# A change to a kernel

A Trainium2 kernel in raw Bass. Each change is traced through the code before it is run; then its result is given, and at the end why.

## The inputs

From the reference program:

~~~python
D_MODEL = 1024
BATCH = 1
SEQ = 512
DEPTH = 1
D_RNN = D_MODEL
RG_HEADS = 4
RG_BLOCK = D_RNN // RG_HEADS
RG_C = 8.0
CONV4_WIDTH = 4
D_CONV = D_MODEL
CONV3_WIDTH = 3
D_FF = ((8 * D_MODEL + 3 * 256 - 1) // (3 * 256)) * 256
PLE_DIM = 256
EPS = 1e-6
IN_SPLITS = (D_RNN, D_RNN, D_CONV, D_CONV, D_CONV, D_MODEL, D_MODEL)
W_IN = sum(IN_SPLITS)
IN_OFFSETS = tuple(int(v) for v in np.cumsum(IN_SPLITS)[:-1])
NEG_INF = -1e30
FORCE_SCORE = 1e9
ROPE_THETA = 500000.0
Q_BLOCK = 128
A_HEADS = 8
A_KV_HEADS = 2
A_HEAD_DIM = 64
A_ROPE_DIM = A_HEAD_DIM // 4
CMP_LEN = 32
CMP_STRIDE = 16
CMP_HIDDEN = 256
SLC_LEN = 64
SLC_TOPK = 16
WINDOW = 512
A_WIDTH = A_HEADS * A_HEAD_DIM
A_KV_WIDTH = A_KV_HEADS * A_HEAD_DIM
B_HEADS = 8
Q_LORA = 256
KV_LORA = 128
B_NOPE = 64
B_ROPE = 32
B_V = 64
B_QK = B_NOPE + B_ROPE
B_WIDTH = B_HEADS * B_V
MIX_WIDTH = A_WIDTH + B_WIDTH
IN_WIDTH = sum(IN_SIZES)
P_HEADS = 8
N_KEYS = 128
N_EXPERTS = N_KEYS * N_KEYS
P_KEY_DIM = 256
P_TOPK = 16
def setup_inputs(seed=0):
    out = dict(first_inputs(seed))
    for name, value in second_inputs(seed + 1).items():
        if name != "x":
            out[name + "_2"] = value
    return out
def setup_inputs(seed=0):
    import zlib
    import numpy as np
    out = dict(_drawn_inputs(seed))
    spreads = {}
    factors = {'b_rg_r': 8.0,
     'b_rg_i': 8.0,
     'g_ple': 6.576,
     'norm1_gain_2': 3.051,
     'nsa_q_gain_2': 8.0,
     'nsa_kc_gain_2': 8.0,
     'nsa_ks_gain_2': 8.0,
     'nsa_kw_gain_2': 8.0,
     'mla_q_lora_gain_2': 5.869,
     'mla_kv_lora_gain_2': 5.195,
     'mla_q_gain_2': 6.182,
     'mla_k_gain_2': 5.782,
     'out_gain_a_2': 5.44,
     'out_gain_b_2': 5.339,
     'norm2_gain_2': 8.0,
     'peer_w_q_2': 5.312,
     'peer_sub_keys_2': 5.328,
     'peer_u_2': 5.869,
     'peer_v_2': 5.294}
    for name, (base, spread) in spreads.items():
        noise = np.random.default_rng([zlib.crc32(name.encode()), seed]).standard_normal(out[name].shape)
        drawn = base * np.exp(spread * noise) if base else spread * noise
        out[name] = __import__('jax').numpy.asarray(drawn.astype(out[name].dtype))
    for name, factor in factors.items():
        out[name] = (out[name] * factor).astype(out[name].dtype)
    return out
~~~

## The kernel

This version passes the check below. Parts that the changes do not touch are left out, as marked.

~~~python
from contextlib import ExitStack
import numpy as np
import concourse.bass as bass
from concourse import mybir
ALU = mybir.AluOpType
ACT = mybir.ActivationFunctionType
F32 = mybir.dt.float32
BF16 = mybir.dt.bfloat16
F16 = mybir.dt.float16
F32R = mybir.dt.float32r
AX_X = mybir.AxisListType.X
P = 128
T = 512
D = 1024
DC = D // P
EPS = 1e-6
HEADS_RG = 4
RG_C = 8.0
FF = 2816
FC = FF // P
A_H, A_G, A_D = 8, 2, 64
A_R = A_H // A_G
A_ROT = 16
CMP_LEN, CMP_STRIDE = 32, 16
N_CMP = (T - CMP_LEN) // CMP_STRIDE + 1
B_H, B_NOPE, B_ROPE, B_V = 8, 64, 32, 64
B_QK = B_NOPE + B_ROPE
Q_LORA = 256
TT = T // P
VW = 2 * A_G * A_D + 3 * A_H
# ... lines 31 to 33 left out
E_H, E_K, N_KEYS = 8, 16, 128
# ... lines 35 to 39 left out
PICKS = E_H * E_K
RARE_TILE = TT - 1
# ... lines 42 to 44 left out
ROW_SLOTS = 8
AMONG_DOTS, EARLY_DOTS, SPREAD_DOTS = 50, 58, 8
TILE_ORDER = [RARE_TILE] + list(range(RARE_TILE))
# ... lines 48 to 57 left out
X_LOADS = 4
RING = 4
UNIT = FC // 2 * P
PAR = {}
def _columns():
    at = 0
# ... lines 64 to 71 left out
U_BLOCK = 0
U_OUT = U_BLOCK + HEADS_RG * 16
# ... lines 74 to 78 left out
U_PLE = U_DOWN2 + DC
U_GATE = U_PLE + 2
U_END1 = U_GATE + DC
U_IN2 = U_END1
U_TOK = U_IN2 + 14
# ... lines 84 to 88 left out
U_WQ = U_OUT2 + DC
U_KEYS = U_WQ + 2 * E_H
# ... lines 91 to 94 left out
    at = 0
# ... lines 96 to 101 left out
N_SPLIT = U_TOK + 2
SPLIT = UNIT
# ... lines 104 to 108 left out
SQ_RING = 4
# ... lines 110 to 113 left out
RG_UNIT = 6
Z_BANKS = 7
# ... lines 116 to 141 left out
class Order:
    def __init__(self, eng, sem):
        self.eng, self.sem, self.base, self.n, self.per = eng, sem, 0, 0, 0
# ... lines 145 to 149 left out
        self.start, self.per = self.base + self.n, per
# ... lines 151 to 154 left out
def build(nc, xT_in, par_in, pT_in, cst_in, stream, pos_in, u_in, v_in, rows_in, out, dense, gelu):
    with ExitStack() as ctx:
        def sb(name, shape, dt=F32, c=ctx):
            return c.enter_context(nc.sbuf_tensor(name, shape, dt))
        def sem(name):
            return ctx.enter_context(nc.semaphore(name))
        ps = ctx.enter_context(nc.psum_tensor("ps", [P, 8, T], F32))
        ring = sb("ring", [P, RING, UNIT])
        par = sb("par", [P, N_PAR])
        cst = sb("cst", [P, N_CST])
        ones = cst[:, 0:P]
# ... lines 166 to 177 left out
        spl = sb("spl", [P, 2, 2, SPLIT], F32R)
# ... lines 179 to 181 left out
        hh = sb("hh", [P, DC, T], F32R)
        hl = sb("hl", [P, DC, T], F32R)
# ... lines 184 to 193 left out
        sp = sb("sp", [P, 6, DC], c=mix)
# ... lines 195 to 229 left out
        vtok = sb("vtok", [P, TT, VW], c=two)
# ... lines 231 to 233 left out
        kz = sb("kz", [P, 2 * A_G, T], c=two)
        kcz = sb("kcz", [P, A_G, N_CMP], c=two)
        pre = ExitStack()
        kcd = sb("kcd", [P, 4, T], c=pre)
        blk = sb("blk", [P, 2, CMP_LEN // 2, A_G * N_CMP], c=pre)
# ... lines 239 to 248 stand in the diff
        rt = sb("rt", [P, 2, 2, T], c=pre)
        ih = sb("ih", [P, DC, T], F32R, c=pre)
        pre.close()
        il = [part[:, k, :] for part, n in ((il0, 4), (il1, 2), (il2, 2)) for k in range(n)]
        mean_in, mean_both, eps_both, both_sq = (cols[:, k, :] for k in range(4))
# ... lines 254 to 263 left out
        qp = sb("qp", [P, 2 * E_H, T], c=queries)
# ... lines 265 to 268 left out
        hu = sb("hu", [P, DC, T], F32R, c=raw)
        lu = sb("lu", [P, DC, T], F32R, c=raw)
# ... lines 271 to 274 left out
        qs = sb("qs", [P, 4, T], c=qs_mem)
# ... lines 276 to 320 left out
        qp_evac, ssq_sqrt, sk_done, sk_evac, rs_ready = (
            sem(v) for v in ("qp_evac", "ssq_sqrt", "sk_done", "sk_evac", "rs_ready"))
# ... lines 323 to 328 left out
        wt_high, wt_low = sem("wt_high"), sem("wt_low")
        wh_ready, wl_ready, qs_used, qs_sum, ssq_sum = (
            sem(v) for v in ("wh_ready", "wl_ready", "qs_used", "qs_sum", "ssq_sum"))
# ... lines 332 to 335 left out
        w_ready = [sem(f"w_ready{s}") for s in range(RING)]
        unit_done = sem("unit_done")
# ... lines 338 to 342 left out
        row_cast, row_ready, raw_high, raw_low = sem("row_cast"), sem("row_ready"), sem("raw_high"), sem("raw_low")
# ... lines 344 to 348 left out
        z_evac, xc_ready, rg_ready, rg_evac = sem("z_evac"), sem("xc_ready"), sem("rg_ready"), sem("rg_evac")
        th_ready, m2_ready, mlt_ready, a_ready = sem("th_ready"), sem("m2_ready"), sem("mlt_ready"), sem("a_ready")
        chunk_done, sp_exp, sp_ready, sp_abs = sem("chunk_done"), sem("sp_exp"), sem("sp_ready"), sem("sp_abs")
# ... lines 352 to 362 left out
        def cc(name, rows=P):
# ... lines 364 to 371 left out
        def root_of(n, qt):
            g, kind, at = GROUPS[n]
            col = (R_MQ + at * TT if kind == "mla" else R_Q + (at * A_G + g) * TT) + qt
            return rr[:, col:col + 1]
        def one_at(k):
# ... lines 377 to 382 stand in the diff
            sp_.dma_start(par[:, :], par_in).then_inc(loaded, 16)
            for k in range(X_LOADS):
                part = slice(k * DC // X_LOADS, (k + 1) * DC // X_LOADS)
                sp_.dma_start(x[:, part, :], xT_in[:, part, :]).then_inc(x_loaded[k], 16)
                if k == 0:
                    sp_.dma_start(cst[:, :], cst_in).then_inc(loaded, 16)
            for s in range(RING):
                sp_.dma_start(ring[:, s, :], stream[s, :, :]).then_inc(w_ready[s], 16)
            def unit_load(i, s):
                sp_.wait_ge(unit_done, i * RING + (s + 1))
                sp_.dma_start(ring[:, s, :], stream[bass.ds(i * RING + (RING + s), 1), :, :]
                              .rearrange("a p n -> p (a n)")).then_inc(w_ready[s], 16)
# ... lines 395 to 402 left out
            for u in range(N_UNITS // RING * RING, N_UNITS):
                sp_.wait_ge(unit_done, u - RING + 1)
                sp_.dma_start(ring[:, u % RING, :], stream[u, :, :]).then_inc(w_ready[u % RING], 16)
            sp_.sem_inc(lo_done, RING)
            def u_load(i, j):
                sp_.wait_ge(lo_done, i * RING + (j + 1))
                unit = u_in[bass.ds(i * RING + j, 1), :, :]
                sp_.dma_start(ring[:, j, 0:D], unit.rearrange("a p n -> p (a n)")).then_inc(w_ready[j], 16)
            def v_load(i, j):
                sp_.wait_ge(lo_done, i * RING + (N_KEYS + j + 1))
                unit = v_in[bass.ds(i * RING + j, 1), :, :]
                sp_.dma_start(ring[:, j, 0:D], unit.rearrange("a p n -> p (a n)")).then_inc(w_ready[j], 16)
# ... lines 415 to 430 left out
            for j in range(RING):
                sp_.wait_ge(unit_done, U_EXP - RING + j + 1)
# ... lines 433 to 473 left out
            for c in range(DC):
                sp_.wait_ge(y_add, c + 1)
                sp_.dma_start(out[:, (c + 4) % DC, :], x[:, (c + 4) % DC, :]).then_inc(out_done, 16)
            sp_.wait_ge(out_done, 16 * DC)
        @block.tensor
# ... lines 479 to 486 stand in the diff
                for k in range(kn):
                    if ready is not None:
                        pe.wait_ge(ready[0], ready[1] + k + 1)
                    for part, rhs in ((0, high), (0, low), (1, high)):
                        m = pe.matmul(ps[:, bank, :], w[:, part, k0 + k * n:k0 + k * n + P], rhs(k),
                                      start=first and k == 0 and part == 0 and rhs is high,
                                      stop=last and k == kn - 1 and part == 1)
                return m
            def x_chunk(bank, u, i=None, per=0, ready=None, at=0, w=None, rows=(hh, hl)):
                pe.wait_ge(wt_low, at + u + 1 if i is None else i * per + (u + 1))
                return split_products(bank, spl[:, u % 2, :, :] if w is None else w, 0, DC, P, lambda k: rows[0][:, k, :],
                                      lambda k: rows[1][:, k, :], True, True, ready)
# ... lines 499 to 503 left out
            def added_column(n):
                pe.wait_ge(col_add, (COLUMNS.index(n) + 1) * (DC - 1))
                rows = (sq7 if n == 7 else sq1)[:, SQ_RING, :]
                for t in range(TT):
                    m = pe.matmul(ps[:, 7, t:t + 1], rows[:, t * P:(t + 1) * P], ones[:, 0:1], start=True, stop=True)
                m.then_inc(col_used, 1)
            def row(n):
                at = COLUMNS.index(n)
                pe.wait_ge(col_inverse, at + 1)
                for t in range(TT):
                    m = pe.matmul(ps[:, 7, t * P:(t + 1) * P], rn[:, 0, t:t + 1].to_broadcast([P, P]), cc("ident"),
                                  start=True, stop=True)
                m.then_inc(row_cast, 1)
            def residual(u, c, at, ready=None):
                pe.wait_ge(x_add, X_BASE[u] + c + 1)
                pe.wait_ge(wt_low, at + c + 1)
                split_products(3 + c % 4, spl[:, c % 2, :, :], 0, DC, P, lambda k: hh[:, k, :], lambda k: hl[:, k, :],
                               True, True, ready).then_inc(unit_done, 1)
            def mixed(c, k0, k1, ready=None):
                if k0 == 0:
                    if c < 4:
                        pe.wait_ge(z_evac, HEADS_RG * 14 + c + 4)
                    else:
                        pe.wait_ge(x_add, X_BASE[U_OUT] + c + 1)
                    pe.wait_ge(wt_low, U_OUT + c + 1)
                return split_products(3 + c % 4, w4[:, :, :] if c == 2 else spl[:, c % 2, :, :], k0 * P, k1 - k0, P, lambda k: mixh[(k0 + k) // 4][:, (k0 + k) % 4, :],
                                      lambda k: mixl[:, k0 + k, :], k0 == 0, k1 == DC, ready)
            def feed(c, u, i=None):
                j = c % 2
                pe.wait_ge(gate_scaled, i * 2 + (c + 1) if i is not None else c + 1)
                x_chunk(2 * j, u, i, 4, (raw_low, 0) if c == 0 else None).then_inc(unit_done, 1)
                if c == 0:
                    added_column(1)
                pe.wait_ge(ff_mul, i * 2 + (c + 1) if i is not None else c + 1)
                x_chunk(2 * j + 1, u + 1, i, 4).then_inc(unit_done, 1)
            def down(half, base, c, i=None):
                at = 0 if i is None else i * 4
                pe.wait_ge(x_add, at + (X_BASE[U_DOWN] + half * DC + c + 1))
                pe.wait_ge(wt_low, at + (base + c + 1))
                if c == 0:
# ... lines 544 to 546 left out
                    m = split_products(3, spl[:, 0, :, :], (FH - 1) * P, 1, P, lambda _: acth[:, FH - 1, :],
                                       lambda _: actl[:, FH - 1, :], False, True)
                else:
                    m = split_products(3 + c % 4, spl[:, c % 2, :, :], 0, FH, P, lambda k: acth[:, k, :],
                                       lambda k: actl[:, k, :], True, True)
                m.then_inc(unit_done, 1)
            pe.wait_ge(loaded, 32)
            added_column(0)
            row(0)
            def recurrence(i):
                for g in range(2):
# ... lines 558 to 565 stand in the diff
                for k in range(k0, len(Z_ORDER)):
# ... lines 567 to 572 stand in the diff
            pe.wait_ge(z_evac, 2)
            for k in range(DC):
                pe.wait_ge(hl_ready, k + 1)
                for u in range(2):
                    if k == 0:
                        pe.wait_ge(wt_low, u + 1)
                    m = split_products(u, spl[:, u, :, :], k * P, 1, P, lambda _: hh[:, k, :], lambda _: hl[:, k, :],
                                       k == 0, k == DC - 1)
                    if k == DC - 1:
                        m.then_inc(unit_done, 1)
# ... lines 583 to 593 stand in the diff
            with pe.Fori(0, FH // 2) as i:
                for j in range(2):
                    feed(1 + j, U_FF + 2 + 2 * j, i)
            pe.wait_ge(ff_act, 2 + FH - 1)
            pe.wait_ge(ff_mul, 2 + FH)
# ... lines 599 to 602 left out
            with pe.Fori(0, FH // 2) as i:
# ... lines 604 to 612 left out
            for g in range(2):
                w = need(U_PLE + g)
                for j in range(4):
                    if g:
                        pe.wait_ge(ple_evac, j + 1)
                    for kk in range(2):
                        m = pe.matmul(ps[:, j, :], w[:, (2 * j + kk) * P:(2 * j + kk + 1) * P], pT[:, kk, :],
                                      start=kk == 0, stop=kk == 1)
                m.then_inc(unit_done, 1)
                if g == 0:
                    added_column(2)
            for c in range(DC):
                if c < 4:
                    pe.wait_ge(ple_evac, 5 + c)
                else:
                    pe.wait_ge(x_add, X_BASE[U_GATE] + c - 3)
                x_chunk(c % 4, U_GATE + c, ready=(raw_low, DC) if c == 0 else None).then_inc(unit_done, 1)
# ... lines 630 to 636 stand in the diff
                if n >= 3:
                    pe.wait_ge(in_evac, n - 2)
                return n % 3
            def made(m, out, units=1):
                m.then_inc(out_ready if _ready(out)[0] == "out_ready" else unit_done, 1 if _ready(out)[0] == "out_ready" else units)
# ... lines 642 to 644 left out
            def sums(out, col, pattern, n):
# ... lines 646 to 664 left out
            def cast(ready, parts):
                n = casts[0]
                casts[0] += 1
                pe.wait_ge(inverse_done, ready)
# ... lines 669 to 676 left out
            def enter(c):
                pe.wait_ge(wt_low, U_IN2 + c + 1)
                made(in_products(into(("in", c)), c, 0, DC), ("in", c))
            def enter_first(k0, k1):
                for c in range(2):
                    if k0 == 0:
                        pe.wait_ge(x_add, X_BASE[U_GATE] + 5 + c)
                        pe.wait_ge(wt_low, U_IN2 + c + 1)
# ... lines 685 to 706 left out
            pe.wait_ge(x_add, X_BASE[U_GATE] + 7)
# ... lines 708 to 732 left out
                enter(12 + r)
            pe.wait_ge(wt_low, U_TOK + 2)
            for t in range(TT):
                bank = into(("tok", t))
                for h in range(2):
# ... lines 738 to 744 stand in the diff
                    r = 2 + t
                    sums(("in", IN_Q + r), S_Q + r * A_G * TT, pair, A_G)
                    turn_of(f"q{r}", qk[:, r, :], "rot_a")
            def later_sums(n):
                out = SQUARES[n]
                if out[0] == "qn":
                    sums(out, S_QN + out[1] * 2 * TT, pair, 2)
                elif out[0] == "qr":
# ... lines 753 to 756 left out
            for j in range(4):
                bank = into(("qn", j))
# ... lines 759 to 764 left out
            for j in range(2):
                bank = into(("qr", j))
# ... lines 767 to 772 left out
            for j in range(4):
                bank = into(("kn", j))
# ... lines 775 to 778 left out
            for t in range(TT):
                bank = into(("vm", t))
# ... lines 781 to 783 left out
            for j in range(4):
                kv, m_ = divmod(j, 2)
                bank = into(("cmp", j))
                pe.wait_ge(blk_ready, kv + 1)
                for h in range(2):
# ... lines 789 to 792 left out
                    m.then_inc(unit_done, 1)
            w = need(U_CMP2)
            bank = into(("kc", 0))
# ... lines 796 to 799 left out
            bank = into(("vc", 0))
# ... lines 801 to 875 left out
                if u > TT:
                    output((u - TT - 1) // TT, (u - TT - 1) % TT)
                if u < GN * TT:
                    turn(u // TT, u % TT)
            norm(5)
# ... lines 881 to 916 stand in the diff
            for c in range(DC):
                for rows in (hh, hl):
                    m = pe.matmul(xt[:, c * P:(c + 1) * P], rows[:, c, TD:T].bitcast(F32), cc("ident"),
                                  start=rows is hh, stop=rows is hl)
            m.then_inc(xt_done, 1)
            def dense_products(bank, w, k0, kn, high, low, first, last):
                for k in range(kn):
                    for part, rhs in ((0, high), (0, low), (1, high)):
                        m = pe.matmul(ps[:, bank, 0:TD], w[:, part, k0 + k * P:k0 + (k + 1) * P], rhs(k),
                                      start=first and k == 0 and part == 0 and rhs is high,
# ... lines 927 to 993 left out
        def _(eng):
            def high_of(n, c):
                eng.wait_ge(hn_ready, HN_AT[n] + c + 1)
                eng.activation(hh[:, c, :], hnt[:, c % 2, :], ACT.Copy).then_inc(hh_ready, 1)
# ... lines 998 to 1002 left out
            def rms(n, width=D):
                eng.wait_ge(ss_ready, n - 4)
                eng.wait_ge(hn_ready, HN_AT[n])
                eng.activation(rstd[:, :], ps[:, 7, :], ACT.Sqrt, scale=1.0 / width, bias=pc("eps")).then_inc(rms_ready, 1)
            def square_of(n, c):
# ... lines 1008 to 1010 left out
                dst = (sq7 if n == 7 else sq1)[:, (c - 1) % SQ_RING, :] if c else ps[:, 7, :]
                eng.activation(dst, x[:, c, :], ACT.Square).then_inc(col_sq, 1)
            def column_root(n):
                at = COLUMNS.index(n)
                eng.wait_ge(col_used, at + 1)
                eng.activation(rn[:, 0, :], ps[:, 7, 0:TT], ACT.Sqrt, scale=1.0 / D, bias=pc("eps")).then_inc(col_root, 1)
            def row_copy(n):
                eng.wait_ge(row_cast, COLUMNS.index(n) + 1)
                eng.activation(rstd[:, :], ps[:, 7, :], ACT.Copy).then_inc(row_ready, 1)
            def raw_parts(n, added, g, high):
                for c in range(DC):
                    eng.wait_ge(x_add, added + c + 1)
# ... lines 1023 to 1029 stand in the diff
            eng.wait_ge(sp_abs, 1)
            eng.activation(sp[:, 1, :], sp[:, 0, :], ACT.Exp, scale=-1.0).then_inc(sp_exp, 1)
            eng.activation(rn[:, 1, 1:2], zero[:, :], ACT.Sqrt)
            for c in range(DC):
                if c % (DC // X_LOADS) == 0:
                    eng.wait_ge(x_loaded[c * X_LOADS // DC], 16)
# ... lines 1036 to 1039 left out
            def z(i, k, func, dst, **kw):
                eng.wait_ge(unit_done, i * 16 + (Z_UNIT[k] + 1))
                eng.activation(dst, ps[:, k % Z_BANKS, :], func, **kw).then_inc(z_evac, 1)
            def mix_parts(n, ready):
                eng.wait_ge(chunk_done, ready)
                eng.activation(mixh[n // 4][:, n % 4, :], merged[:, n, :], ACT.Copy).then_inc(mix_high, 1)
            def head(i, first=False):
                for k, (name, a) in enumerate(Z_ORDER):
                    if k == 6:
                        for g, (dst, b) in enumerate(((r_g, "b_r"), (i_g, "b_i"))):
                            for o in range(2):
                                if o:
# ... lines 1052 to 1060 stand in the diff
                            eng.activation(th[:, o, :], r_g[:, o, :], ACT.Tanh, scale=sp[:, 4, one_at(i * 2 + o)])\
                                .then_inc(th_ready, 1)
                        for o in range(2):
                            eng.activation(a_t[:, o, :], r_g[:, o, :], ACT.Exp, scale=sp[:, 5, one_at(i * 2 + o)])\
                                .then_inc(a_ready, 1)
                        for o in range(2):
# ... lines 1067 to 1086 left out
            def feed(c, u, at, i=None):
                j = c % 2
                eng.wait_ge(gate_scaled, i * 2 + (2 + c + 1) if i is not None else 2 + c + 1)
                eng.activation(sg[:, j, :], sg[:, j, :], ACT.Silu).then_inc(silu_done, 1)
                eng.wait_ge(ff_mul, i * 2 + (2 + c + 1) if i is not None else 2 + c + 1)
# ... lines 1092 to 1104 left out
            for g in range(2):
                eng.wait_ge(unit_done, U_PLE + g + 1)
# ... lines 1107 to 1111 left out
            for c in range(DC):
                eng.wait_ge(gate_root, c + 1)
                eng.activation(ps[:, c % 4, :], ps[:, c % 4, :], ACT.Sigmoid).then_inc(gate_done, 1)
                eng.wait_ge(x_add, X_BASE[U_GATE] + c + 1)
                eng.activation(ih[:, c, :], x[:, c, :], ACT.Copy, scale=pc("norm1", at=c)).then_inc(in_high, 1)
                if c > 2:
                    eng.wait_ge(in_add, 2 * (c - 2))
                for k in range(2):
                    dst = sq3[:, 2 * k + (c - 1) % 2, :] if c else ps[:, 7 - k, :]
                    eng.activation(dst, x[:, c, :], ACT.Square, scale=pc("g_final", at=c) if k else 1.0).then_inc(in_sq, 1)
# ... lines 1122 to 1133 left out
            for o, (kind, j) in enumerate(OUTPUTS):
                name, v = _ready((kind, j))
                eng.wait_ge(out_ready if name == "out_ready" else unit_done, v)
# ... lines 1137 to 1165 left out
                elif kind in ("qn", "kn"):
                    for a in range(2):
                        rows = slice(a * B_NOPE, (a + 1) * B_NOPE)
# ... lines 1169 to 1189 left out
            eng.activation(rr[0:A_G * N_CMP, R_KC:R_KC + 1], ps[0:A_G * N_CMP, 3, S_KC:S_KC + 1], ACT.Sqrt, scale=1.0 / A_D,
                           bias=par[0:A_G * N_CMP, PAR["eps"]:PAR["eps"] + 1]).then_inc(root_done, 1)
# ... lines 1192 to 1223 left out
            for half in range(2):
                if half:
                    rms(6, B_H * B_V)
                for c in range(4 * half, 4 * half + 4):
                    eng.wait_ge(hn_ready, HN_AT[5] + c + 1)
                    eng.activation(hh[:, c, :], oall[:, c, :], ACT.Copy).then_inc(out_high, 1)
            raw_parts(7, X_BASE[U_OUT2] + 4, "norm2", hu)
            column_root(7)
            for c in range(2 * E_H):
# ... lines 1233 to 1237 left out
                eng.wait_ge(unit_done, U_WQ + c + 1)
                eng.activation(qp[:, c, :], ps[:, c % 4, :], ACT.Copy).then_inc(qp_evac, 1)
                if c >= 4:
                    eng.wait_ge(qs_used, c // 2 - 1)
                eng.activation(qs[:, c % 4, :], ps[:, c % 4, :], ACT.Square).then_inc(qp_evac, 1)
            def high(e, j):
                eng.wait_ge(w_ready[j % RING], e * (16 // RING) + (16 * (U_EXP // RING + 1) - j % RING * (16 // RING)))
                eng.wait_ge(e_done, e + 1)
                eng.activation(spl[:, j % 2, 0, 0:D], ring[:, j % RING, 0:D], ACT.Copy).then_inc(hi_done, 1)
            eng.sem_inc(e_done, 2)
            eng.wait_ge(unit_done, U_KEYS)
# ... lines 1249 to 1255 left out
            for t in TILE_ORDER:
                for b in range(4):
                    eng.wait_ge(sk_done, n + 1)
                    for j in range(2):
                        h = 2 * b + j
                        eng.activation(s_sb[:, t, 2 * h:2 * h + 2, :].rearrange("p a n -> p (a n)"),
                                       ps[:, n % 4, j * 256:(j + 1) * 256], ACT.Copy,
                                       scale=ssq[:, 0, t * E_H + h:t * E_H + h + 1]).then_inc(sk_evac, 1)
                    n += 1
            eng.wait_ge(sk_evac, 2 * 4 * TT)
            eng.sem_inc(gelu_done, 4)
# ... lines 1267 to 1281 left out
            for j in range(4):
                eng.sem_inc(gelu_saved[j], 16)
            for k in range(2):
                eng.sem_inc(g_stored[k], 16)
# ... lines 1286 to 1323 left out
        def _(dve):
            step = Order(dve, dve_order)
            def pair_sum(h):
                dve.wait_ge(qp_evac, 4 * h + 4)
                dve.tensor_tensor(qs[:, 2 * h % 4, :], qs[:, 2 * h % 4, :], qs[:, (2 * h + 1) % 4, :], ALU.add).then_inc(qs_sum, 1)
# ... lines 1329 to 1346 left out
            def column_inverse(n):
                at = COLUMNS.index(n)
                dve.wait_ge(col_root, at + 1)
                dve.reciprocal(rn[:, 0, :], rn[:, 0, :]).then_inc(col_inverse, 1)
            def add_square(n, c):
                rows = sq7 if n == 7 else sq1
# ... lines 1353 to 1355 left out
                dve.tensor_tensor(ps[:, 7, :] if c < DC - 1 else rows[:, SQ_RING, :], ps[:, 7, :],
                                  rows[:, (c - 1) % SQ_RING, :], ALU.add).then_inc(col_add, 1)
            def raw_part(n, c, g, high, low):
                dve.wait_ge(raw_high, (COLUMNS.index(n) - 1) * DC + c + 1)
                dve.scalar_tensor_tensor(out=low[:, c, :], in0=x[:, c, :], scalar=pc(g, at=c), in1=high[:, c, :].bitcast(F32),
                                         op0=ALU.mult, op1=ALU.subtract).then_inc(raw_low, 1)
                if c:
                    add_square(n, c)
            dve.sem_inc(x_add, 4)
            def fma(dst, a, w, b):
                step(dve.scalar_tensor_tensor(out=dst, in0=a, scalar=w, in1=b, op0=ALU.mult, op1=ALU.add))
            dve.wait_ge(loaded, 32)
            lam = pc("lam", DC)
            step(dve.tensor_scalar(sp[:, 2, :], lam, -1.0, None, ALU.mult))
            dve.tensor_tensor(sp[:, 0, :], lam, sp[:, 2, :], ALU.max).then_inc(sp_abs, 1)
            step(dve.tensor_scalar(sp[:, 2, :], sp[:, 2, :], 0.0, None, ALU.max))
            for c in range(1, DC):
# ... lines 1373 to 1391 stand in the diff
            def z_is(i, k):
                dve.wait_ge(z_evac, i * 14 + (Z_BANKS + k + 1))
            def conv4(i, a):
                z_is(i, a)
                c = i * 2 + a
                step(dve.tensor_scalar(xc[:, a, :], rxp[:, a, 0:T], pd("conv4_w", c), pd("conv4_b", c), ALU.mult, ALU.add))
                for k in range(1, 3):
                    fma(xc[:, a, :], rxp[:, a, k:k + T], pd("conv4_w", c + k * DC), xc[:, a, :])
                dve.scalar_tensor_tensor(out=xc[:, a, :], in0=rxp[:, a, 3:3 + T], scalar=pd("conv4_w", c + 3 * DC),
                                         in1=xc[:, a, :], op0=ALU.mult, op1=ALU.add).then_inc(xc_ready, 1)
# ... lines 1402 to 1409 left out
            def join(i, a):
# ... lines 1411 to 1413 left out
                z_is(i, 7 if a == 0 else 13)
                step(dve.tensor_tensor(zb["cb"][:, a, :], zb["cb"][:, a, :], zb["gc"][:, a, :], ALU.mult))
                dve.tensor_tensor(merged[:, one_at(i * 2 + a), :].rearrange("p a t -> p (a t)"), hs[:, a, :],
                                  zb["cb"][:, a, :], ALU.add).then_inc(chunk_done, 1)
            def mix_part(n, ready):
# ... lines 1419 to 1427 stand in the diff
                conv3(i, 0)
                for a in range(2):
                    dve.wait_ge(th_ready, i * 2 + (a + 1))
# ... lines 1431 to 1437 stand in the diff
                for a in range(2):
                    dve.wait_ge(mlt_ready, i * 2 + (a + 1))
                    dve.wait_ge(a_ready, i * 2 + (a + 1))
                    step(dve.tensor_tensor(i_g[:, a, :], i_g[:, a, :], mlt[:, a, :], ALU.mult))
                    step(dve.tensor_tensor_scan(out=hs[:, a, :], data0=a_t[:, a, :], data1=i_g[:, a, :], initial=0.0,
                                                op0=ALU.mult, op1=ALU.add))
# ... lines 1444 to 1446 left out
            for i in range(HEADS_RG):
                head(i, i == 0)
            def residual(u, c):
                dve.wait_ge(unit_done, u + c + 1)
                dve.tensor_tensor(x[:, c, :], x[:, c, :], ps[:, 3 + c % 4, :], ALU.add).then_inc(x_add, 1)
            for k in range(DC - 2, DC):
                mix_part(k, k + 1)
            dve.sem_inc(ff_act, 2)
            dve.sem_inc(ff_mul, 2)
            dve.sem_inc(gate_scaled, 2)
# ... lines 1457 to 1473 left out
            def feed(c, u, at, i=None):
                j = c % 2
                dve.wait_ge(unit_done, i * 4 + (u + 1) if i is not None else u + 1)
                dve.tensor_tensor(sg[:, j, :], ps[:, 2 * j, :], rstd[:, :], ALU.mult).then_inc(gate_scaled, 1)
                dve.wait_ge(silu_done, i * 2 + (c + 1) if i is not None else c + 1)
                dve.tensor_tensor(sg[:, j, :], sg[:, j, :], ps[:, 7, :], ALU.mult).then_inc(ff_root, 1)
                dve.wait_ge(unit_done, i * 4 + (u + 2) if i is not None else u + 2)
                dve.wait_ge(ff_root, i * 2 + (c + 1) if i is not None else c + 1)
                dve.tensor_tensor(sg[:, j, :], sg[:, j, :], ps[:, 2 * j + 1, :], ALU.mult).then_inc(ff_mul, 1)
                dve.wait_ge(ff_high, i * 2 + (c + 1) if i is not None else c + 1)
# ... lines 1484 to 1489 left out
            dve.sem_inc(x_add, 4)
# ... lines 1491 to 1507 left out
            def in_squares(c):
# ... lines 1509 to 1511 left out
                for k in range(2):
                    total = ps[:, 7 - k, :]
                    dve.tensor_tensor(total if c < DC - 1 else sq3[:, 4 + k, :], total, sq3[:, 2 * k + (c - 1) % 2, :],
                                      ALU.add).then_inc(in_add, 1)
            for c in range(DC):
                gated = ps[:, c % 4, :]
                dve.wait_ge(unit_done, U_GATE + c + 1)
# ... lines 1519 to 1524 left out
                dve.tensor_tensor(x[:, c, :], x[:, c, :], gated, ALU.add).then_inc(x_add, 1)
# ... lines 1526 to 1538 left out
            dve.reciprocal(cols[:, 0:2, :], cols[:, 0:2, :]).then_inc(in_inverse, 1)
# ... lines 1540 to 1550 left out
            def inverse(cols, n, rows=P):
                dve.wait_ge(root_done, n)
                dve.reciprocal(rr[0:rows, cols], rr[0:rows, cols]).then_inc(inverse_done, 1)
# ... lines 1554 to 1613 left out
            for s in range(2):
                dve.wait_ge(in_evac, OUT_AT["qr", s] + 1)
                a, b = halves_of(f"qr{s}", mqr[:, s, :], 2)
                for j in range(4):
                    part = slice(j * B_ROPE, (j + 1) * B_ROPE)
# ... lines 1619 to 1651 left out
            for g in range(A_G):
                lo, part = slice(g * A_D, (g + 1) * A_D), slice(g * N_CMP, (g + 1) * N_CMP)
# ... lines 1654 to 1662 left out
            def shares(n, qt):
# ... lines 1664 to 1671 left out
                else:
                    col = 2 * P + (g * A_R + at) * 3 + ("cmp", "slc", "win").index(kind)
# ... lines 1674 to 1712 left out
            def top16(lists, between=None):
                for half in range(2):
                    part = slice(8 * half, 8 * half + 8)
# ... lines 1716 to 1727 left out
            def dot(s, i=None):
                row = s % ROW_SLOTS
                count = 16 * (s // ROW_SLOTS + 1)
# ... lines 1731 to 1739 left out
            for n, i in enumerate(TILE_ORDER):
# ... lines 1741 to 1779 left out
                else:
                    dve.scalar_tensor_tensor(out=place, in0=sel[:, i, 1, :], scalar=float(N_KEYS), in1=sel[:, i, 0, :],
                                             op0=ALU.mult, op1=ALU.add).then_inc(place_ready, 1)
# ... lines 1783 to 1794 left out
            def weight_low(at, i=None, per=0):
                dve.wait_ge(hi_done, at + 1 if i is None else i * per + (at + 1))
# ... lines 1797 to 1808 left out
            dve.sem_inc(gx_done, 8)
            dve.sem_inc(gx_evac, SPREAD_BANKS)
# ... lines 1811 to 1830 left out
            first, left = last + 1, PICKS - s
# ... lines 1832 to 1847 left out
            def add_row(i, s):
                dve.wait_ge(v_row[s % ROW_SLOTS], i * 32 + 16 * (s // ROW_SLOTS + 1))
                dve.wait_ge(acc_done, i * 16 + (s + 1))
                dve.scalar_tensor_tensor(out=acc, in0=rows_of[s % ROW_SLOTS], scalar=dots[:, one_at(i * 16 + s)],
                                         in1=acc, op0=ALU.mult, op1=ALU.add).then_inc(acc_done, 1)
# ... lines 1853 to 1870 left out
            for c in range(DC):
                dve.wait_ge(y_part, c + 1)
                xs = x[:, (c + 4) % DC, :]
                dve.tensor_tensor(xs, xs, ps[:, (c + 4) % DC, :], ALU.add).then_inc(y_add, 1)
        @block.gpsimd
        def _(pool):
            pool.iota(iota[:, :, :], pattern=[[1, N_KEYS], [0, 2]], base=0, channel_multiplier=0,
                      allow_small_or_imprecise_dtypes=True).then_inc(iota_ready, 1)
            def unit_parts(j, count, n=D, w=None):
                w = spl[:, j % 2, :, :] if w is None else w
                pool.tensor_tensor(w[:, 0, 0:n], ring[:, j, 0:n], zero[:, :].to_broadcast([P, n]), ALU.add).then_inc(wt_high, 1)
                pool.wait_ge(wt_high, count)
                pool.tensor_tensor(w[:, 1, 0:n], ring[:, j, 0:n], w[:, 0, 0:n].bitcast(F32), ALU.subtract).then_inc(wt_low, 1)
            pool.memset(zero[:, :], 0.0).then_inc(zero_ready, 1)
            pool.wait_ge(zero_ready, 1)
            for j in range(RING):
                pool.wait_ge(w_ready[j], 16)
                if j == 3:
                    pool.wait_ge(unit_done, 2)
                elif j == 2:
                    pool.wait_ge(col_used, 1)
                unit_parts(j, j + 1, w=w3[:, :, :] if j == 2 else None)
            def group(i, j, n=D):
# ... lines 1894 to 1906 stand in the diff
            pool.wait_ge(chunk_done, 2 + DC - 1)
            unit_parts(2, U_OUT + 3, w=w4[:, :, :])
            single(U_OUT + 3)
            with pool.Fori(U_OUT // RING + 1, U_DOWN // RING) as i:
                for j in range(RING):
                    group(i, j)
            for u in range(U_DOWN // RING * RING, U_FF2 + 2):
                single(u, UNIT if U_DOWN <= u < U_FF2 else D)
            with pool.Fori((U_FF2 + 2) // RING, U_DOWN2 // RING) as i:
                for j in range(RING):
                    group(i, j)
# ... lines 1918 to 1930 stand in the diff
                .then_inc(kr_copied, 1)
            pool.wait_ge(kr_copied, 1)
            for c in range(DC + 2 * E_H):
                u = U_OUT2 + c
                pool.wait_ge(w_ready[u % RING], 16 * (u // RING + 1))
                pool.wait_ge(unit_done, u - 1 if c >= 2 else N_SPLIT)
                unit_parts(u % RING, N_SPLIT + c + 1)
            def column(i, j):
                pool.wait_ge(hi_done, i * RING + (j + 1))
                pool.tensor_tensor(spl[:, j % 2, 1, 0:D], ring[:, j, 0:D], spl[:, j % 2, 0, 0:D].bitcast(F32),
                                   ALU.subtract).then_inc(lo_done, 1)
            def u_gather(s):
                if s == 0:
                    pool.wait_ge(place_ready, 1)
                    pool.wait_ge(sk_evac, 8 * TT)
# ... lines 1946 to 1993 left out
def _constants():
    c = np.zeros((P, N_CST), np.float32)
    put = lambda name, v: c.__setitem__((slice(None), slice(*CST[name])), v)
    row = np.arange(P)
# ... lines 1998 to 2042 left out
    at = np.cumsum((0, 512, 128, 128, 128, 128, 128, 128, 24, Q_LORA, 128, B_ROPE))
# ... lines 2044 to 2105 left out
~~~

## The check

Each version is built for the chip and then run in the instruction-level simulator with its race detector on. The run must end, and the outputs must be finite and agree with the reference within bounds. A version can fail by a data race, a semaphore race, a deadlock, NaN or inf, wrong values, a read of memory that it has not written, or a refusal by the build. The simulator fills memory that was never written with NaN and refuses most reads of bytes that still belong to an earlier tile.

## Change 1, to the kernel above

~~~diff
--- before.py
+++ after.py
@@ -239,10 +239,12 @@
         with ExitStack() as brief:
             sq3 = sb("sq3", [P, 6, T], F32, c=brief)
         hid = sb("hid", [P, 2, 2, A_G * N_CMP], c=pre)
+        sb("hid_end", [P, 8], c=pre)
         cq = sb("cq", [P, 3, T], c=pre)
         kr = sb("kr", [P, T], c=pre)
         sqs = sb("sqs", [P, 4, T], c=pre)
         sqc = sb("sqc", [A_D, A_G * N_CMP], c=pre)
+        sb("sqc_end", [P, 2], c=pre)
         with ExitStack() as brief:
             il2 = sb("il2", [P, 2, T], F32R, c=brief)
         mqr = sb("mqr", [P, 2, T], c=pre)
@@ -377,6 +379,13 @@
             return slice(k, k + 1) if isinstance(k, int) else bass.ds(k, 1)
         def pd(name, idx):
             return par[:, one_at(idx + PAR[name])]
+        def parts_of(u):
+            if u == U_IN2 + 2:
+                return hh[:, 0:4, :].rearrange("p (a k) t -> p a (k t)", a=2)
+            if u >= U_TOK:
+                rows = (hl, hh)[u - U_TOK][:, :, :].rearrange("p c t -> p (c t)")
+                return rows[:, 0:8 * VW].rearrange("p (a n) -> p a n", a=2)
+            return spl[:, u % 2, :, :]
         block = ctx.enter_context(nc.Block())
         @block.sync
         def _(sp_):
@@ -479,8 +488,6 @@
         def _(pe):
             def need(u, i=None, per=0):
                 v = 16 * (u // RING + 1)
-                if u < N_SPLIT:
-                    pe.wait_ge(wt_low, u + 1 if i is None else i * per + (u + 1))
                 pe.wait_ge(w_ready[u % RING], v if i is None else i * (16 * per // RING) + v)
                 return ring[:, u % RING, :]
             def split_products(bank, w, k0, kn, n, high, low, first, last, ready=None):
@@ -558,8 +565,10 @@
                     w = need(RG_UNIT + g, i, 16)
                     for o in range(2):
                         pe.wait_ge(rg_evac, i * 4 + (2 * g + o + 1))
+                        if g == 0 and o:
+                            pe.wait_ge(z_evac, i * 14 + Z_BANKS)
                         for kk in range(2):
-                            m = pe.matmul(ps[:, 7, :], w[:, (2 * kk + o) * P:(2 * kk + o + 1) * P],
+                            m = pe.matmul(ps[:, 7 - o, :], w[:, (2 * kk + o) * P:(2 * kk + o + 1) * P],
                                           xc[:, kk, :], start=kk == 0, stop=kk == 1)
                         m.then_inc(unit_done if o else rg_ready, 1)
             def head(i, k0):
@@ -567,6 +576,7 @@
                     if k == 6:
                         pe.wait_ge(xc_ready, i * 2 + 2)
                         recurrence(i)
+                        pe.wait_ge(rg_evac, i * 4 + 2 + 4)
                     pe.wait_ge(z_evac, i * 14 + (k + 1))
                     w = w3[:, :, :] if k == k0 == 2 else None
                     x_chunk(k % Z_BANKS, Z_UNIT[k], i, 16, w=w).then_inc(unit_done, 1)
@@ -583,11 +593,11 @@
             head(0, 2)
             with pe.Fori(0, HEADS_RG - 1) as i:
                 head(i + 1, 0)
-            for c in range(2):
+            for c in range(3):
                 mixed(c, 0, DC - 2, (mix_low, 0) if c == 0 else None)
-            for c in range(2):
+            for c in range(3):
                 mixed(c, DC - 2, DC, (mix_low, DC - 2) if c == 0 else None).then_inc(unit_done, 1)
-            for c in range(2, DC):
+            for c in range(3, DC):
                 mixed(c, 0, DC).then_inc(unit_done, 1)
             feed(0, U_FF)
             row(1)
@@ -630,7 +640,7 @@
                 if c == 0:
                     row(2)
             def in_products(bank, c, k0, k1, ready=None):
-                return split_products(bank, spl[:, (U_IN2 + c) % 2, :, :], k0 * P, k1 - k0, P, lambda k: ih[:, k0 + k, :],
+                return split_products(bank, parts_of(U_IN2 + c), k0 * P, k1 - k0, P, lambda k: ih[:, k0 + k, :],
                                       lambda k: il[k0 + k], k0 == 0, k1 == DC, ready)
             def into(out):
                 n = OUT_AT[out]
@@ -738,7 +748,7 @@
                     for k in range(4):
                         for n, (chunk, part) in enumerate(((ih[:, 4 * h + k, :], 0), (ih[:, 4 * h + k, :], 1), (il[4 * h + k], 0))):
                             m = pe.matmul(ps[:, bank, 0:VW], chunk[:, t * P:(t + 1) * P],
-                                          spl[:, (U_TOK + h) % 2, part, k * VW:(k + 1) * VW],
+                                          parts_of(U_TOK + h)[:, part, k * VW:(k + 1) * VW],
                                           start=h == 0 and k == 0 and n == 0, stop=h == 1 and k == 3 and n == 2)
                 made(m, ("tok", t), 2)
                 if t < 2:
@@ -881,36 +891,37 @@
             norm(6)
             for c in range(DC):
                 residual(U_OUT2, c, N_SPLIT, (out_low, 0) if c == 0 else None)
-            for c in range(2 * E_H + 1):
-                if c < 2 * E_H:
-                    if c >= 4:
-                        pe.wait_ge(qp_evac, 2 * (c - 3))
-                    x_chunk(c % 4, c, ready=(raw_low, 2 * DC) if c == 0 else None, at=N_SPLIT + DC, rows=(hu, lu)).then_inc(unit_done, 1)
-                    if c == 0:
-                        added_column(7)
-                    elif c == 1:
-                        row(7)
-                if c and c % 2 == 0:
-                    h = c // 2 - 1
-                    pe.wait_ge(qs_sum, h + 1)
-                    for t in range(TT):
-                        col = t * E_H + h
-                        m = pe.matmul(ps[:, 6, col:col + 1], qs[:, 2 * h % 4, t * P:(t + 1) * P], ones[:, 0:1],
-                                      start=True, stop=True)
-                    m.then_inc(qs_used, 1)
+            def head_sum(h):
+                pe.wait_ge(qs_sum, h + 1)
+                for t in range(TT):
+                    col = t * E_H + h
+                    m = pe.matmul(ps[:, 6, col:col + 1], qs[:, 2 * h % 4, t * P:(t + 1) * P], ones[:, 0:1],
+                                  start=True, stop=True)
+                m.then_inc(qs_used, 1)
+            for c in range(2 * E_H):
+                if c >= 4:
+                    pe.wait_ge(qp_evac, 2 * (c - 3))
+                x_chunk(c % 4, c, ready=(raw_low, 2 * DC) if c == 0 else None, at=N_SPLIT + DC, rows=(hu, lu)).then_inc(unit_done, 1)
+                if c == 0:
+                    added_column(7)
+                elif c == 1:
+                    row(7)
+                if c >= 3 and c % 2:
+                    head_sum((c - 3) // 2)
             need(U_KEYS)
             need(U_KEYS + 1)
-            n = 0
-            for t in TILE_ORDER:
-                for b in range(4):
-                    if n >= 4:
-                        pe.wait_ge(sk_evac, 2 * (n - 3))
-                    for j in range(4):
-                        c = 4 * b + j
-                        m = pe.matmul(ps[:, n % 4, j * P:(j + 1) * P], qp[:, c, t * P:(t + 1) * P],
-                                      ring[:, (U_KEYS + c // 8) % RING, (c % 8) * P:(c % 8 + 1) * P], start=True, stop=True)
-                    m.then_inc(sk_done, 1)
-                    n += 1
+            for n in range(4 * TT):
+                if n < 4:
+                    pe.wait_ge(qp_evac, 2 * (2 * E_H - 3 + n))
+                else:
+                    pe.wait_ge(sk_evac, 2 * (n - 3))
+                if n == 3:
+                    head_sum(E_H - 1)
+                for j in range(4):
+                    c, t = 4 * (n % 4) + j, TILE_ORDER[n // 4]
+                    m = pe.matmul(ps[:, n % 4, j * P:(j + 1) * P], qp[:, c, t * P:(t + 1) * P],
+                                  ring[:, (U_KEYS + c // 8) % RING, (c % 8) * P:(c % 8 + 1) * P], start=True, stop=True)
+                m.then_inc(sk_done, 1)
             pe.wait_ge(sk_evac, 32)
             pe.sem_inc(unit_done, 2)
             pe.wait_ge(hl_ready, 2 * DC)
@@ -1023,7 +1034,7 @@
                     eng.activation(high[:, c, :], x[:, c, :], ACT.Copy, scale=pc(g, at=c)).then_inc(raw_high, 1)
                     square_of(n, c)
             eng.sem_inc(z_evac, Z_BANKS)
-            eng.sem_inc(rg_evac, 1)
+            eng.sem_inc(rg_evac, 2)
             eng.wait_ge(zero_ready, 1)
             eng.activation(rn[:, 1, 0:1], zero[:, :], ACT.Exp)
             eng.wait_ge(loaded, 32)
@@ -1052,9 +1063,9 @@
                                     eng.wait_ge(unit_done, i * 16 + (RG_UNIT + g + 1))
                                 else:
                                     eng.wait_ge(rg_ready, i * 2 + (g + 1))
-                                eng.activation(dst[:, o, :], ps[:, 7, :], ACT.Sigmoid, bias=pd(b, i * 2 + o))\
+                                eng.activation(dst[:, o, :], ps[:, 7 - o, :], ACT.Sigmoid, bias=pd(b, i * 2 + o))\
                                     .then_inc(rg_evac, 1)
-                        eng.wait_ge(rg_evac, i * 4 + 5)
+                        eng.wait_ge(rg_evac, i * 4 + 6)
                         if first:
                             eng.wait_ge(sp_ready, 2)
                         for o in range(2):
@@ -1373,19 +1384,6 @@
                 add_square(0, c)
             column_inverse(0)
             scale_parts(0, "g_mix")
-            dve.wait_ge(sp_exp, 1)
-            step(dve.tensor_scalar(sp[:, 3, :], sp[:, 1, :], 2.0, None, ALU.add))
-            step(dve.reciprocal(sp[:, 3, :], sp[:, 3, :]))
-            step(dve.tensor_tensor(sp[:, 3, :], sp[:, 1, :], sp[:, 3, :], ALU.mult))
-            step(dve.tensor_tensor(sp[:, 4, :], sp[:, 3, :], sp[:, 3, :], ALU.mult))
-            step(dve.memset(sp[:, 5, :], 2.0 / 17))
-            for n in (15, 13, 11, 9, 7, 5, 3, 1):
-                step(dve.tensor_tensor(sp[:, 5, :], sp[:, 5, :], sp[:, 4, :], ALU.mult))
-                step(dve.tensor_scalar(sp[:, 5, :], sp[:, 5, :], 2.0 / n, None, ALU.add))
-            step(dve.tensor_tensor(sp[:, 5, :], sp[:, 5, :], sp[:, 3, :], ALU.mult))
-            step(dve.tensor_tensor(sp[:, 2, :], sp[:, 2, :], sp[:, 5, :], ALU.add))
-            dve.tensor_scalar(sp[:, 4, :], sp[:, 2, :], RG_C, None, ALU.mult).then_inc(sp_ready, 1)
-            dve.tensor_scalar(sp[:, 5, :], sp[:, 2, :], -RG_C, None, ALU.mult).then_inc(sp_ready, 1)
             step(dve.memset(rxp[:, :, 0:3], 0.0))
             step(dve.memset(prod[:, :, 0:2], 0.0))
             dve.sem_inc(chunk_done, 2)
@@ -1419,9 +1417,25 @@
                 dve.wait_ge(mix_high, ready)
                 dve.tensor_tensor(mixl[:, n, :], merged[:, n, :], mixh[n // 4][:, n % 4, :].bitcast(F32), ALU.subtract)\
                     .then_inc(mix_low, 1)
+            def softplus():
+                dve.wait_ge(sp_exp, 1)
+                step(dve.tensor_scalar(sp[:, 3, :], sp[:, 1, :], 2.0, None, ALU.add))
+                step(dve.reciprocal(sp[:, 3, :], sp[:, 3, :]))
+                step(dve.tensor_tensor(sp[:, 3, :], sp[:, 1, :], sp[:, 3, :], ALU.mult))
+                step(dve.tensor_tensor(sp[:, 4, :], sp[:, 3, :], sp[:, 3, :], ALU.mult))
+                step(dve.memset(sp[:, 5, :], 2.0 / 17))
+                for n in (15, 13, 11, 9, 7, 5, 3, 1):
+                    step(dve.tensor_tensor(sp[:, 5, :], sp[:, 5, :], sp[:, 4, :], ALU.mult))
+                    step(dve.tensor_scalar(sp[:, 5, :], sp[:, 5, :], 2.0 / n, None, ALU.add))
+                step(dve.tensor_tensor(sp[:, 5, :], sp[:, 5, :], sp[:, 3, :], ALU.mult))
+                step(dve.tensor_tensor(sp[:, 2, :], sp[:, 2, :], sp[:, 5, :], ALU.add))
+                dve.tensor_scalar(sp[:, 4, :], sp[:, 2, :], RG_C, None, ALU.mult).then_inc(sp_ready, 1)
+                dve.tensor_scalar(sp[:, 5, :], sp[:, 2, :], -RG_C, None, ALU.mult).then_inc(sp_ready, 1)
             def head(i, first=False):
                 conv4(i, 0)
                 conv4(i, 1)
+                if first:
+                    softplus()
                 if not first:
                     for a in range(2):
                         mix_part(i * 2 + (a - 2), i * 2 + (a - 1))
@@ -1431,7 +1445,7 @@
                     step(dve.tensor_scalar(mlt[:, a, :], th[:, a, :], 1.0, None, ALU.add))
                     step(dve.reciprocal(mlt[:, a, :], mlt[:, a, :]))
                     dve.tensor_tensor(mlt[:, a, :], mlt[:, a, :], th[:, a, :], ALU.mult).then_inc(m2_ready, 1)
-                dve.wait_ge(rg_evac, i * 4 + 5)
+                dve.wait_ge(rg_evac, i * 4 + 6)
                 dve.wait_ge(xc_ready, i * 2 + 2)
                 for a in range(2):
                     step(dve.tensor_tensor(i_g[:, a, :], i_g[:, a, :], xc[:, a, :], ALU.mult))
@@ -1894,13 +1908,25 @@
                 pool.wait_ge(w_ready[j], i * 16 + 16)
                 pool.wait_ge(unit_done, i * RING + (j - 1))
                 unit_parts(j, i * RING + (j + 1), n)
-            def single(u, n=D):
+            def single(u, n=D, free=None):
                 pool.wait_ge(w_ready[u % RING], 16 * (u // RING + 1))
-                pool.wait_ge(unit_done, u - 1)
-                unit_parts(u % RING, u + 1, n)
-            with pool.Fori(1, U_OUT // RING) as i:
-                for j in range(RING):
-                    group(i, j)
+                pool.wait_ge(unit_done, u - 1 if free is None else free)
+                unit_parts(u % RING, u + 1, n, parts_of(u))
+            def whole(count):
+                pool.wait_ge(wt_low, count)
+                pool.sem_inc(wt_high, 1)
+                pool.sem_inc(wt_low, 1)
+            def of_head(i, k):
+                if RG_UNIT <= k < RG_UNIT + 2:
+                    return whole(i * 16 + k)
+                pool.wait_ge(w_ready[k % RING], i * (16 * 16 // RING) + 16 * (k // RING + 1))
+                pool.wait_ge(unit_done, i * 16 + (k - 3 if RG_UNIT + 2 <= k < RG_UNIT + 4 else k - 1))
+                unit_parts(k % RING, i * 16 + (k + 1))
+            for k in range(RING, 16):
+                of_head(0, k)
+            with pool.Fori(1, HEADS_RG) as i:
+                for k in range(16):
+                    of_head(i, k)
             single(U_OUT)
             single(U_OUT + 1)
             pool.wait_ge(w_ready[2], 16 * (U_OUT // RING + 1))
@@ -1918,13 +1944,17 @@
             with pool.Fori(U_DOWN2 // RING, U_PLE // RING) as i:
                 for j in range(RING):
                     group(i, j, UNIT)
-            with pool.Fori(U_PLE // RING, U_TOK // RING) as i:
-                for j in range(RING):
-                    group(i, j)
-            for u in range(U_TOK, N_SPLIT):
-                pool.wait_ge(w_ready[u % RING], 16 * (u // RING + 1))
-                pool.wait_ge(unit_done, u - 1)
-                unit_parts(u % RING, u + 1, 4 * VW)
+            for u in range(U_PLE, U_GATE):
+                whole(u)
+            for u in range(U_GATE, U_TOK):
+                if u == U_IN2 + 2:
+                    single(u, free=U_IN2)
+                elif u in (U_GATE, U_GATE + 1, U_IN2 + 4):
+                    single(u, free=u - 3)
+                else:
+                    single(u)
+            for h in range(2):
+                single(U_TOK + h, 4 * VW, free=(U_IN2, U_IN2 + 3)[h])
             pool.wait_ge(unit_done, N_SPLIT)
             pool.wait_ge(turn_ready, 1)
             pool.tensor_copy(mqk[B_NOPE:B_QK, B_H:, :], kr[B_NOPE:B_QK, :].unsqueeze(1).to_broadcast([B_ROPE, B_H, T]))\
~~~

### Trace

1. Hunks in order.
- Two pad tiles, `hid_end` (32 B) and `sqc_end` (8 B), in `pre`.
- `parts_of`: unit `U_IN2+2` splits into `hh[:,0:4]`, `U_TOK` into `hl`, `U_TOK+1` into `hh`, the rest into `spl`.
- `need` loses its `wt_low` wait.
- `recurrence` writes bank `7-o`, with new `z_evac` and `rg_evac` waits on PE.
- `mixed` keeps three groups open.
- `in_products` and the token matmuls read `parts_of`.
- `head_sum` runs later; the key loop gains `qp_evac` waits.
- `rg_evac` starts at 2; ACT reads bank `7-o`; ACT and DVE wait for `i*4+6`.
- `softplus` moves into head 0.
- Pool: `whole`, `of_head`, `single(free=)`.

2. Pads. `hid` goes 992→1024 B; behind `sqc` (248 B) comes a pad of 8 B. Neither pad is accessed. `il2` and `mqr` shift together. The SBUF total cannot be formed; the two pads themselves are 40 B.

3. `rg_evac`, start 2, four increments per head. Is bank 7 or 6 rewritten before ACT has read it?
- (g0,o0) waits for `4i+1`: the previous head's third evacuation, bank 7. At i=0 the preset meets it, as the preset of 1 met the old wait.
- (g0,o1) waits for `4i+2`, the previous bank-6 evacuation.
- (g1,o0) waits for `4i+3`, this head's first evacuation (bank 7). (g1,o1) waits for `4i+4`, the second (bank 6).
- i=3: waits 13, 14, 15, 16; the count ends at 18 = `3*4+6`, matching the ACT and DVE waits.

4. Bank 6 is shared with the z ring (`k % 7`, k=6 and 13). `z_evac` starts at 7, so `i*14+7` means all 14 chunks of head i-1 are evacuated, k=13 included. That covers the new write. Chunk k=6 is then held by `pe.wait_ge(rg_evac, i*4+2+4)`, all four gate evacuations. ACT does those at `k == 6`, needing only `rg_ready` and `unit_done` from the recurrence matmuls already issued, so no cycle forms.

5. `whole`. Can two increments meet one wait? `whole(6)` waits for `wt_low>=6`, which implies `wt_high` is 6, then raises both to 7. `whole(7)` raises both to 8. Unit 8 then brings `wt_high` to 9, its `count`, and `wt_low` to 9, the PE wait `u+1`. Each count has one increment that can reach it.

6. `of_head`. `w_ready` target `64i+16(k//4+1)` equals `16(u//4+1)` for u=16i+k.
- k=8 writes `spl` 0, last read by unit 4 now that 6 is unsplit; wait `16i+5`.
- k=9 writes `spl` 1, last read by unit 5; wait `16i+6`.
- k=10 waits for `16i+9`, unit 8 done. i=1, k=0 waits for 15, unit 14 done. i=3, k=15 waits for 62, beyond unit 61.
Every slot is released by its last reader.

7. `need` without `wt_low`. The printed callers below `N_SPLIT` are the RG and PLE units, which read `ring` directly after `w_ready`. Unit 10 reloads slot 2 after `unit_done>=7`, raised by the last matmul on unit 6. The ring stays guarded in both directions.

8. `mixed`, c=0..2 on banks 3, 4, 5, one group per bank. c=2 waits for `z_evac` 62 = 42+7+12+1, chunk k=12, bank 5. It also needs `wt_low` 67. Pool produces that after `single(64)` (`unit_done` 63), `single(65)` (64) and `chunk_done` 9, none of which needs a `mixed` completion, and it writes `w4` rather than `spl`. `unit_done` still rises in the order 65, 66, 67, so `single(67)` at 66 follows unit 65 on `spl` 1.

9. Late units. Some offsets are left out; relative to `U_PLE`=p (a multiple of 4 by the old loop bounds): gate p+2, `U_IN2` p+10, `U_TOK` p+24.
- p+2 (`spl` 0) waits for p-1, unit p-2 done; p+3 waits for p, unit p-1 done. Those are the last readers, since PLE is unsplit.
- `U_IN2+2` writes `hh` after `unit_done>=U_IN2`, the last gate chunk, which reads `hh` and `hl`. Shape is [P,2,1024] with n=D.
- `U_IN2+3` (`spl` 1) waits for `U_IN2+2`, unit `U_IN2+1` done. `U_IN2+4` (`spl` 0) waits for `U_IN2+1`, unit `U_IN2` done.
- VW=256+24=280; 8·VW=2240 ≤ 4096; each part is 1120 = 4·VW, as read by `k*VW:(k+1)*VW`, k≤3.
- `U_TOK` writes `hl` after `U_IN2`. `U_TOK+1` writes `hh` after `U_IN2+3`, the completion of unit `U_IN2+2`, its reader.
`hh` and `hl` are F32R SBUF like `spl`, so the Pool operands keep their form. PE reads follow `wt_low` `U_IN2+c+1` and `U_TOK+2`. The printed `in_products` take `ih`/`il`, not `hh`. The next printed ACT write of `hh` (`out_high`) comes after ACT's `OUTPUTS` loop has waited on the token matmuls. The PE lines that order `enter(c)` are partly left out.

10. `head_sum(h)` now runs after chunk 2h+3. ACT's square at c waits for `qs_used` `c//2-1`: c=4 needs 1, given after c=3; c=6 needs 2, given after c=5; c=14 and 15 need 6, given after c=13. `head_sum(h)` needs `qp_evac` 4h+4 (chunk 2h+1), whose square needs only `qs_used` h-1. The chain advances, and the `qs` slot waits are unchanged.

11. Key loop. Banks 0..3 last held chunks 12..15. Waits are 26, 28, 30, 32, meaning both ACT reads of chunk 12+n; the Trainium skill, "PSUM — Partial Sum Buffer", gives ScalarE a strict FIFO queue, and these waits include the later of the two reads. `qp` reads are c=0..3, 4..7, 8..11, 12..15, all inside those counts. `head_sum(7)` is issued at n=3, before the first `sk_evac` wait at n=4, so the `ssq` scale that ACT needs can be produced. The reader of bank 6 is left out. `c`, `t` and the bank match the old nest for n=0, 5 (b=1, tile 0) and 15.

12. `softplus`. It carries its `sp_exp` wait along. It follows `conv4(0,1)`, which needs only z chunks 0 and 1; ACT waits for `sp_ready` 2 at k=6, later. `sp[:,2]` was written by earlier `step` instructions. Its neighbours `conv4`, `conv3` and the memsets touch no `sp` bytes. The DVE heads are a Python loop, so the `step` count stays static.

13. Weighing. No traced wait is short, unreachable or ambiguous. The riskiest new accesses are the Pool write of `U_TOK+1` into `hh`, closed by `free=(U_IN2, U_IN2 + 3)[h]`, and the gate matmul into bank 6, closed by `pe.wait_ge(z_evac, i * 14 + Z_BANKS)` and `pe.wait_ge(rg_evac, i * 4 + 2 + 4)`. The residual risk lies in left-out lines and shifted addresses. The version is expected to pass.

Verdict before the run: it passes the check (chance of passing: 82 in 100).

### Result

The version passed the check. It also gave the right result on a Trainium2 chip.

## Why change 1 passed

A near version failed with a semaphore race:

~~~text
SemaphoreRace: PE (I-1024) waits for semaphore $147 wt_low >= 6, which can be met by Pool (I-13156) (incremented it to 6) and also by Pool (I-13158) (incremented it to 7): on hardware the wait may pass after either.
~~~

From that version to this one:

~~~diff
--- before.py
+++ after.py
@@ -1913,10 +1913,11 @@
                 pool.wait_ge(unit_done, u - 1 if free is None else free)
                 unit_parts(u % RING, u + 1, n, parts_of(u))
-            def whole():
+            def whole(count):
+                pool.wait_ge(wt_low, count)
                 pool.sem_inc(wt_high, 1)
                 pool.sem_inc(wt_low, 1)
             def of_head(i, k):
                 if RG_UNIT <= k < RG_UNIT + 2:
-                    return whole()
+                    return whole(i * 16 + k)
                 pool.wait_ge(w_ready[k % RING], i * (16 * 16 // RING) + 16 * (k // RING + 1))
                 pool.wait_ge(unit_done, i * 16 + (k - 3 if RG_UNIT + 2 <= k < RG_UNIT + 4 else k - 1))
@@ -1944,6 +1945,6 @@
                 for j in range(RING):
                     group(i, j, UNIT)
-            for _ in range(2):
-                whole()
+            for u in range(U_PLE, U_GATE):
+                whole(u)
             for u in range(U_GATE, U_TOK):
                 if u == U_IN2 + 2:
~~~

Units `RG_UNIT` and `RG_UNIT + 1` of each head are no longer split, so `whole` keeps `wt_high` and `wt_low` in step with bare `pool.sem_inc` calls. In the kernel before the change, the counts for these units came from the `tensor_tensor` instructions in `unit_parts`.

PE reads unit 5 from `spl` after `pe.wait_ge(wt_low, ...)` at 6. That count must come from the subtract that writes the unit's low part. `pool.wait_ge(wt_low, count)`, called as `whole(i * 16 + k)`, holds the bare increment until that subtract has signalled. `whole(6)` waits for 6 and raises the count to 7, and `whole(7)` waits for 7 and raises it to 8.

The near version lacked this wait. Its message says PE's `wt_low >= 6` can be met by I-13156 (to 6) or by I-13158 (to 7). By the counts in the printed Pool code, these are unit 5's subtract, the sixth increment, and the `pool.sem_inc(wt_low, 1)` of the first `whole`, the seventh.

The deciding rule behind the message: an increment that could meet a wait in place of one that the wait counted must be ordered after the wait or after the increments that the wait counted. The Trainium skill, "PSUM — Partial Sum Buffer", gives the mechanism. Semaphore operations run on the sequencer, which waits only for earlier instructions to be dispatched, not completed. On a chip the bare increment could therefore supply the sixth count early, and PE could read an unfinished low part (not run).

The trace in hindsight. Step 5 decided the case: it tested `whole` for two increments meeting one wait and closed it with the `wt_low` wait, the line the near version lacked. Step 13 ranked the `hh` write and bank 6 as riskiest and did not name `whole`.

Several steps rested on left-out lines or inference:
- Step 2 on the SBUF total.
- Steps 4 and 6 on `Z_ORDER` and `Z_UNIT`.
- Step 7 on unprinted callers of `need`.
- Step 9 on `U_PLE` as a multiple of 4, on `_ready` and on the `enter` order.
- Step 11 on the reader of bank 6.
- Step 12 on `conv3`.

The pass settles these for the check, and the chip run gave right values.

To carry over. When a change replaces a producer's work with a bare `sem_inc` to keep a count in step, check that the engine first waits for the count of the previous real producer, or that the bare increment is otherwise ordered after that producer's increment or after the consumer's wait. Otherwise a consumer's wait can be met before that producer completes.
